# A change to a kernel

A Trainium2 kernel in raw Bass. Each change is traced through the code before it is run; then its result is given, and at the end why.

## The inputs

From the reference program:

~~~python
D_MODEL = 1024
BATCH = 1
SEQ = 1024
DEPTH = 1
CONV_WIDTH = 4
RMS_EPS = 1e-6
LRU_WIDTH = D_MODEL
LRU_HEADS = 16
LRU_HEAD_DIM = LRU_WIDTH // LRU_HEADS
LRU_C = 8.0
SSD_INNER = 2 * D_MODEL
SSD_HEAD_DIM = 64
SSD_HEADS = SSD_INNER // SSD_HEAD_DIM
SSD_GROUPS = 4
SSD_HEADS_PER_GROUP = SSD_HEADS // SSD_GROUPS
SSD_STATE = 128
SSD_CHUNK = 128
SSD_CONV_DIM = SSD_INNER + 2 * SSD_GROUPS * SSD_STATE
PEER_HEADS = 8
PEER_KEYS = 128
PEER_EXPERTS = PEER_KEYS * PEER_KEYS
PEER_TOPK = 16
PEER_QUERY_DIM = 256
PEER_HALF = PEER_QUERY_DIM // 2
PEER_TOKEN_BLOCK = 128
IN_DIM = LRU_WIDTH + SSD_INNER + SSD_CONV_DIM + SSD_HEADS + 2 * D_MODEL
kernel_name = 'hybrid_rglru_ssd_peer_block'
~~~

The reference program's inputs, by name, type and shape:

~~~text
x: float32 [1, 1024, 1024]
c: float32 [1, 1024]
w_ada: float32 [1, 1024, 6144]
b_ada: float32 [1, 6144]
norm_pre_mix: float32 [1, 1024]
norm_post_mix: float32 [1, 1024]
norm_pre_ffn: float32 [1, 1024]
norm_post_ffn: float32 [1, 1024]
w_in: float32 [1, 1024, 8224]
lru_conv_w: float32 [1, 4, 1024]
lru_conv_b: float32 [1, 1024]
lru_wa: float32 [1, 16, 64, 64]
lru_ba: float32 [1, 1024]
lru_wx: float32 [1, 16, 64, 64]
lru_bx: float32 [1, 1024]
lru_lambda: float32 [1, 1024]
ssd_conv_w: float32 [1, 4, 3072]
ssd_conv_b: float32 [1, 3072]
ssd_dt_bias: float32 [1, 32]
ssd_a_log: float32 [1, 32]
ssd_d: float32 [1, 32]
ssd_norm_w: float32 [1, 2048]
w_lru_out: float32 [1, 1024, 1024]
w_ssd_out: float32 [1, 2048, 1024]
w_o: float32 [1, 1024, 1024]
peer_wq: float32 [1, 1024, 2048]
peer_sub_keys: float32 [1, 8, 2, 128, 128]
peer_down: float32 [1, 16384, 1024]
peer_up: float32 [1, 16384, 1024]
~~~

## The kernel

This version passes the check below. Parts that the changes do not touch are left out, as marked.

~~~python
from contextlib import ExitStack
import concourse.bass as bass
from concourse import mybir
F32 = mybir.dt.float32
F32R = mybir.dt.float32r
BF16 = mybir.dt.bfloat16
U32 = mybir.dt.uint32
ALU = mybir.AluOpType
ACT = mybir.ActivationFunctionType
AX = mybir.AxisListType
P = 128
T = 1024
TB = T // P
TH = 512
D = 1024
# ... lines 16 to 29 left out
NA = 3
# ... lines 31 to 44 left out
class Machine:
    def __init__(self, nc, stack):
        self.nc, self.stack = nc, stack
        self.phase_sems = []
    def sb(self, stack, name, shape, dt=F32):
        return stack.enter_context(self.nc.sbuf_tensor(name, shape, dt))
    def ps(self, stack, name, shape, dt=F32):
        return stack.enter_context(self.nc.psum_tensor(name, shape, dt))
    def kept_sem(self, name):
        return self.stack.enter_context(self.nc.semaphore(name))
    def sem(self, name):
        self.phase_sems.append(self.nc.alloc_semaphore(name))
        return self.phase_sems[-1]
# ... lines 58 to 62 left out
def vectors_and_norm(m, inp, keep):
    nc = m.nc
    with ExitStack() as st:
# ... lines 66 to 120 left out
        with nc.Block() as block:
            @block.sync
            def _(sp):
# ... lines 124 to 137 left out
                for n in range(FIRST):
                    piece(n)
                    for t in (2 * n, 2 * n + 1):
                        sp.dma_start(x_in[:, t, :], inp["x"][0, t * P:(t + 1) * P, :]).then_inc(x_loaded[t // 2], 16)
                for g, (seg, norm) in enumerate(((2, "norm_post_mix"), (5, "norm_post_ffn"))):
                    sp.dma_start(gate_rows[:, g, :], inp["b_ada"][0, seg * D:(seg + 1) * D].partition_broadcast(P)
                                 ).then_inc(row_vecs_loaded, 16)
                    sp.dma_start(norm_rows[:, g, :], inp[norm][0].partition_broadcast(P)).then_inc(row_vecs_loaded, 16)
# ... lines 146 to 162 left out
            def _(act):
# ... lines 164 to 170 left out
                act.activation(std[:], ssq[:], ACT.Sqrt, bias=eps[:], scale=1.0 / D).then_inc(std_ready, 1)
                for n in range(TURNS):
                    k, half = divmod(n, 2)
                    act.wait_ge(full_ready, n + 1)
                    act.copy(hT[0][:, k, half * TH:(half + 1) * TH], h_full[:, n % 2, :]).then_inc(hi_ready, 1)
# ... lines 176 to 237 left out
            def _(pe):
# ... lines 239 to 263 left out
                pe.wait_ge(xn_ready, TB)
# ... lines 265 to 278 left out
def wait_from(eng, sem, value):
    if not isinstance(value, int) or value > 0:
        eng.wait_ge(sem, value)
# ... lines 282 to 284 left out
    for sem in sems:
# ... lines 286 to 288 left out
def project_in(m, inp, keep, scratch):
# ... lines 290 to 297 left out
    with ExitStack() as st:
# ... lines 299 to 328 left out
        exp_done, v_done, sqrt_done = m.sem("lru_exp_tanh"), m.sem("lru_v_done"), m.sem("lru_sqrt_done")
# ... lines 330 to 343 left out
        with nc.Block() as block:
            @block.sync
            def _(sp):
                sp.dma_start(dt_raw[:], inp["w_in"][0, :, COL_DT:COL_DT + SH].rearrange("(k p) n -> p k n", p=P)
                             ).then_inc(small_loaded, 16)
                sp.dma_start(dt_bias[:], inp["ssd_dt_bias"][0].partition_broadcast(P)).then_inc(small_loaded, 16)
                def load(col):
                    def body(i, u):
                        wait_from(sp, lo_done, i - 1)
                        sp.dma_start(w_raw[:, u], w_in(col, i)).then_inc(w_loaded[u], 16)
                    return body
# ... lines 355 to 365 left out
            def _(pool):
# ... lines 367 to 373 left out
                def cut(i, u, seg=0):
                    pool.wait_ge(w_loaded[u], of_buffer(i, u) + 16)
                    wait_from(pool, mm_done, i - 1)
                    alone(pool, pool_passed)
                    pool.tensor_copy(w_hi[:, u], w_raw[:, u]).then_inc(hi_done, 1)
                    pool.wait_ge(hi_done, i + 1)
                    pool.tensor_tensor(w_lo[:, u], w_raw[:, u], w_hi[:, u].bitcast(F32), ALU.subtract
                                       ).then_inc(lo_done, 1)
# ... lines 382 to 439 left out
            def _(act):
# ... lines 441 to 443 left out
                act.copy(fin[0:SH, 0, :], ps_g[0:SH].rearrange("p a b -> p (a b)")).then_inc(dt_done, 1)
# ... lines 445 to 450 left out
                def conv(i, u, seg):
                    act.wait_ge(mm_done, i + 1)
                    wait_from(act, conv_step, i * 4 - 4)
                    act.copy(pre[:, u, CW - 1:], ps[u][:].rearrange("p h n -> p (h n)")).then_inc(evac_done, 1)
                    if seg == 1:
# ... lines 456 to 459 left out
                        act.dma_start(scratch["xbc"][bass.ds((i - B_XBC) * P, P), :], fin[:, u]).then_inc(stored[u], 16)
# ... lines 461 to 468 left out
                def lru(j, q):
                    if q < 2:
                        act.wait_ge(lru_mm, j * 2 + q + 2)
                        if q == 0:
                            act.wait_ge(ix_done, j + 1)
                            act.wait_ge(exp_done, j * 2 + 1)
# ... lines 475 to 478 left out
                    if q == 1:
# ... lines 480 to 482 left out
                        act.activation(a_[:], r_[:], ACT.Exp, scale=sp_out[:, bass.ds(j, 1)]).then_inc(exp_done, 1)
                        act.activation(th[:], r_[:], ACT.Tanh, scale=sp_in[:, bass.ds(j, 1)]).then_inc(exp_done, 1)
# ... lines 485 to 487 left out
                    if q == 3:
                        act.wait_ge(scan_done, j + 2)
                        act.dma_start(scratch["y_lru"][bass.ds(j * P, P), :], hl[:]).then_inc(h_stored, 16)
# ... lines 491 to 498 left out
            def _(dve):
# ... lines 500 to 503 left out
                dve.tensor_tensor(sp_in[:, KD:].rearrange("p (t h) -> p t h", h=SH),
                                  ps_dt[:, 0:TB * SH].rearrange("p (t h) -> p t h", h=SH),
                                  dt_bias[:].unsqueeze(1).to_broadcast([P, TB, SH]), ALU.add).then_inc(sp_dve, 1)
# ... lines 507 to 545 left out
                with dve.Fori(0, KD) as j:
                    dve.wait_ge(exp_done, j * 2 + 3)
# ... lines 548 to 556 left out
def ssd(m, inp, keep, scratch):
# ... lines 558 to 564 left out
    with ExitStack() as st:
# ... lines 566 to 594 left out
        ps_s = m.ps(st, "p2_s", [P, 512])
        ps_y = m.ps(st, "p2_y", [P, 512])
        ps_q = m.ps(st, "p2_q", [P, 512])
        loaded = [m.sem(f"chunk_loaded{i}") for i in range(2)]
# ... lines 599 to 609 left out
        def heads(ap):
# ... lines 611 to 616 left out
        with nc.Block() as block:
            @block.sync
            def _(sp):
                sp.dma_start(a_row[:], inp["ssd_a_log"][0].partition_broadcast(P)).then_inc(rows_loaded, 16)
                sp.dma_start(d_row[:], inp["ssd_d"][0].partition_broadcast(P)).then_inc(rows_loaded, 16)
                def load(c, u):
                    wait_from(sp, yg_done, c * 4 - 4)
                    sp.dma_start(xbc[:, u], scratch["xbc"].rearrange("(k p) t -> p k t", p=P)[:, :, bass.ds(c * P, P)]
                                 ).then_inc(loaded[u], 16)
                    sp.dma_start(zc[:, u], scratch["z"].rearrange("(k p) t -> p k t", p=P)[:, :, bass.ds(c * P, P)]
                                 ).then_inc(loaded[u], 16)
# ... lines 628 to 668 left out
            def _(pe):
# ... lines 670 to 677 left out
                def turn(c, u, g):
                    n = c * 4 + g
                    if g == 0:
                        pe.wait_ge(loaded[u], of_buffer(c, u) * 2 + 32)
# ... lines 682 to 706 left out
                def multiply(c, u, g):
# ... lines 708 to 711 left out
                    pe.matmul(ps_s[:], bt[:, v], xdd[:, v], start=True, stop=True).then_inc(state_mm, 1)
# ... lines 713 to 749 left out
            def _(act):
# ... lines 751 to 757 left out
                def step(c, u, g):
# ... lines 759 to 762 left out
                    act.copy(xt[:, v], ps_x[:]).then_inc(xt_done, 1)
# ... lines 764 to 781 left out
                def keep_sum(c, g):
                    act.wait_ge(ss_done, c * 4 + g + 1)
                    alone(act, act_passed)
                    act.copy(token_slice(ss_all, g, 1, c).rearrange("p o t -> p (o t)"), ps_q[:, 0:P]).then_inc(ss_kept, 1)
# ... lines 786 to 790 left out
            def _(dve):
# ... lines 792 to 828 left out
                def add_state(c, u, g):
                    n = c * 4 + g
                    dve.wait_ge(state_mm, n + 1)
                    dve.tensor_tensor(state[:, g], state_dec[:], ps_s[:], ALU.add).then_inc(state_done, 1)
# ... lines 833 to 858 left out
def merge(m, inp, keep, scratch):
# ... lines 860 to 866 left out
    with ExitStack() as st:
# ... lines 868 to 887 left out
        def stages(eng, start, step, early=None):
# ... lines 889 to 900 left out
        with nc.Block() as block:
            @block.sync
            def _(sp):
# ... lines 904 to 910 left out
                def step(q, half, kind, gg, j):
# ... lines 912 to 915 left out
                    w = inp["w_lru_out"][0] if kind == 0 else inp["w_ssd_out"][0, (kind - 1) * D:kind * D, :]
# ... lines 917 to 922 left out
                    sp.dma_start(gates[:, j], scratch["gates"][bass.ds(n * P + min(kind, 1) * D, P),
                                                               half * TH:(half + 1) * TH]).then_inc(g_loaded[j], 16)
                    if q == STAGES - 2:
                        sp.dma_start(w_o[:, bass.ds(n, 1), :].rearrange("p o d -> p (o d)").bitcast(F32),
                                     inp["w_o"][0, bass.ds(n * P, P), :]).then_inc(w_o_loaded, 16)
                for n in range(KD):
                    sp.dma_start(first_raw[:, n], scratch["y_lru"][n * P:(n + 1) * P, 0:TH]).then_inc(first_loaded[n], 16)
# ... lines 930 to 942 left out
            def _(act):
                def high(q, n, j):
                    s = n + q * KD
                    half, kind = divmod(q, KINDS)
                    if isinstance(s, int):
                        act.wait_ge(first_loaded[n], 16)
                    elif kind == 0:
# ... lines 950 to 953 left out
                    src = first_raw[:, n] if isinstance(s, int) else y_raw[:, j]
                    act.copy(y_hi[q % 2][:, bass.ds(n, 1), :].rearrange("p o t -> p (o t)"), src).then_inc(y_hi_done, 1)
                def cut(q, half, kind, gg, j):
                    u, b = j % 2, gg * 4 + (q * KD + j)
                    act.wait_ge(w_loaded[u], (b - u) * 8 + 16)
                    act.wait_ge(mm_done, b + 1)
                    act.copy(w_hi[:, j], w_raw[:, u]).then_inc(hi_done, 1)
# ... lines 961 to 976 left out
                stages(act, start, step, early=cut)
            @block.vector
            def _(dve):
                ahead(dve, y_lo_done, part_done, by=4)
                ahead(dve, add_done)
                def low(q, n, j):
                    s = n + q * KD
                    at = lambda ap: ap[q % 2][:, bass.ds(n, 1), :].rearrange("p o t -> p (o t)")
                    src = first_raw[:, n] if isinstance(s, int) else y_raw[:, j]
# ... lines 986 to 1051 left out
def post_mix(m, inp, keep, scratch):
    nc = m.nc
    ident, mod, gate_rows = keep["ident"], keep["mod"], keep["gate_rows"]
    DH = D // 2
    with ExitStack() as st:
        mg = [m.sb(st, "merged_hi", [P, KD, T], F32R), keep["merged_lo"]]
        wo = [m.sb(st, "w_o_hi", [P, KD, D], F32R), keep["w_o"]]
        x_in = m.sb(st, "x_res", [P, 2, D])
        junk = m.sb(st, "pm_square", [P, D])
        x1 = m.sb(st, "x1_sb", [P, 2, D])
        xn = m.sb(st, "x1_normed", [P, D])
        h2 = m.sb(st, "h2_sb", [P, 2, KD, P])
        stat = m.sb(st, "pm_stat", [P, TB, 2, 3])
# ... lines 1065 to 1074 left out
        def slices():
            for n in range(2 * KD):
                which, k = n % 2, n // 2
                yield n, which, k
        def low(eng, which, k):
            hi, lo = (mg, wo)[which]
            eng.wait_ge(hi_done, 2 * k + which + 1)
            eng.tensor_tensor(lo[:, k, :], lo[:, k, :].bitcast(F32), hi[:, k, :].bitcast(F32), ALU.subtract
                              ).then_inc(lo_done[which], 1)
        with nc.Block() as block:
            @block.sync
            def _(sp):
                def load_x(t):
                    sp.dma_start(x_in[:, t % 2], inp["x"][0, t * P:(t + 1) * P, :]).then_inc(x_loaded[t % 2], 16)
                load_x(0)
                load_x(1)
                for t in range(TB):
                    sp.wait_ge(x1_done, t + 1)
                    sp.dma_start(scratch["x1"][t * P:(t + 1) * P, :], x1[:, t % 2]).then_inc(stored[t % 2], 16)
                    if t + 2 < TB:
                        load_x(t + 2)
                    sp.wait_ge(h2_done, KD * (t + 1))
                    sp.dma_start(scratch["h2"].rearrange("(k p) t -> p k t", p=P)[:, :, t * P:(t + 1) * P],
                                 h2[:, t % 2]).then_inc(h_stored[t % 2], 16)
                for u in range(2):
                    sp.wait_ge(stored[u], 8 * TB)
                    sp.wait_ge(h_stored[u], 8 * TB)
# ... lines 1102 to 1107 left out
            def _(act):
                act.wait_ge(eps_set, 1)
                for n, which, k in slices():
                    hi, lo = (mg, wo)[which]
                    act.copy(hi[:, k, :], lo[:, k, :].bitcast(F32)).then_inc(hi_done, 1)
                for t in range(TB):
                    for which in range(2):
                        s = 2 * t + which
                        if which == 0:
# ... lines 1117 to 1121 left out
                        act.activation(junk[:], src, ACT.Square, accum_out=stat[:, t, which, 0:1]).then_inc(ssq_done, 1)
                        act.wait_ge(ssq_done, s + 1)
                        act.activation(stat[:, t, which, 1:2], stat[:, t, which, 0:1], ACT.Sqrt, bias=eps[:],
                                       scale=1.0 / D).then_inc(std_done, 1)
# ... lines 1126 to 1132 left out
            def _(dve):
                for k in range(KD):
                    low(dve, 0, k)
                for t in range(TB):
                    for which in range(2):
                        dve.wait_ge(std_done, 2 * t + which + 1)
                        dve.reciprocal(stat[:, t, which, 2:3], stat[:, t, which, 1:2]).then_inc(rec_done, 1)
                        dve.wait_ge(rec_done, 2 * t + which + 1)
                        if which == 0:
# ... lines 1142 to 1154 left out
            def _(pe):
# ... lines 1156 to 1162 left out
                for t in range(TB):
                    if t >= 2:
                        pe.wait_ge(part_done, t - 1)
                    for half in range(2):
                        n = 0
                        for k in range(KD):
                            if t == 0 and half == 0:
                                for which in range(2):
                                    pe.wait_ge(lo_done[which], k + 1)
# ... lines 1172 to 1179 left out
                turn(TB - 1)
PH, PK, TOPK = 8, 128, 16
HP = 2 * PH
SEL_STEPS = 24
SCORES_READ = 6
def selection(m, st, tag):
    b = {}
    for name, shape, dt in (("scores", [P, 2, 2, PK], F32), ("scores_rest", [P, 2, PK], F32), ("top", [P, 2, TOPK], F32),
                            ("idx", [P, 2, TOPK], U32), ("idx_f", [P, 2, TOPK], F32),
                            ("cand", [P, TOPK, TOPK], F32), ("cand_rest", [P, TOPK, TOPK], F32),
                            ("cv", [P, 2, TOPK], F32), ("ci", [P, TOPK], U32), ("ij", [P, 2, TOPK], U32),
                            ("ij_f", [P, 2, TOPK], F32), ("neg_max", [P, 2], F32), ("hit", [P, 2, TOPK, TOPK], F32),
                            ("pick", [P, 2, 2, TOPK], F32),
                            ("exp", [P, 2, TOPK], F32), ("exp_sum", [P, 2], F32), ("inv", [P, 2], F32)):
        b[name] = m.sb(st, f"{tag}_{name}", shape, dt)
    return b
def select_keys(dve, b, step, n):
    sc, rest, top, idx = b["scores"][:, n % 2], b["scores_rest"], b["top"], b["idx"]
    def after(k):
        wait_from(dve, step, n * SEL_STEPS + k)
# ... lines 1200 to 1212 left out
    dve.tensor_tensor(b["cand"][:], top[:, 0].unsqueeze(2).to_broadcast([P, TOPK, TOPK]),
                      top[:, 1].unsqueeze(1).to_broadcast([P, TOPK, TOPK]), ALU.add).then_inc(step, 1)
def select_picks(dve, b, step, iota, n, keys):
    idx, cv = b["idx"], b["cv"][:, n % 2]
    def after(k):
        wait_from(dve, step, n * SEL_STEPS + k)
# ... lines 1219 to 1232 left out
    dve.tensor_scalar(b["ij"][:, 1], b["ci"][:], TOPK - 1, None, ALU.bitwise_and).then_inc(step, 1)
# ... lines 1234 to 1236 left out
    dve.tensor_tensor(b["hit"][:], b["ij_f"][:].unsqueeze(3).to_broadcast([P, 2, TOPK, TOPK]),
                      iota[:, 0:TOPK].unsqueeze(1).unsqueeze(1).to_broadcast([P, 2, TOPK, TOPK]), ALU.is_equal
                      ).then_inc(step, 1)
    after(22)
    dve.tensor_tensor(b["hit"][:], b["hit"][:], b["idx_f"][:].unsqueeze(2).to_broadcast([P, 2, TOPK, TOPK]),
# ... lines 1242 to 1244 left out
def select_act(act, b, step, exp_done, n):
    act.wait_ge(step, n * SEL_STEPS + 17)
    u = n % 2
    act.activation(b["exp"][:, u], b["cv"][:, u], ACT.Exp, bias=b["neg_max"][:, u:u + 1], accum_out=b["exp_sum"][:, u:u + 1]
                   ).then_inc(exp_done, 1)
def select_rows(dve, b, step, n, id_f, ids, named):
    dve.wait_ge(step, n * SEL_STEPS + 24)
    dve.scalar_tensor_tensor(id_f, b["pick"][:, n % 2, 0], float(PK), b["pick"][:, n % 2, 1], ALU.mult, ALU.add).then_inc(named[0], 1)
    dve.wait_ge(named[0], named[1])
    dve.tensor_copy(ids, id_f).then_inc(named[0], 1)
def select_weights(dve, b, exp_done, inv_done, n, weight, chosen):
    u = n % 2
    dve.wait_ge(exp_done, n + 1)
    dve.reciprocal(b["inv"][:, u:u + 1], b["exp_sum"][:, u:u + 1]).then_inc(inv_done, 1)
    dve.wait_ge(inv_done, n + 1)
    dve.tensor_scalar(weight, b["exp"][:, u], b["inv"][:, u:u + 1], None, ALU.mult).then_inc(chosen, 1)
def expert_keep(m, stack, keep):
    keep["chosen"] = m.sb(stack, "chosen", [P, 2, 3, P])
# ... lines 1263 to 1268 stand in the diff
    ident, h2, x_tok = keep["ident"], keep["h2T"], keep["x_tok"]
    row_f, row_g, row_ids, chosen, iota = (keep[n] for n in ("row_f", "row_g", "row_ids", "chosen", "iota_row"))
    with ExitStack() as st:
# ... lines 1272 to 1276 left out
        key_hi = m.sb(st, "keys_hi", [P, HP, P], F32R)
        key_lo = m.sb(st, "keys_lo", [P, HP, P], F32R)
        w_raw = m.sb(st, "wq_raw", [P, 2, KD, P])
        w_hi = m.sb(st, "wq_hi", [P, 2, KD, P], F32R)
# ... lines 1281 to 1293 stand in the diff
        keys_loaded, keys_turned, keys_cut = m.sem("keys_loaded"), m.sem("keys_turned"), m.sem("keys_cut")
        w_loaded = [m.sem(f"wq_loaded{i}") for i in range(2)]
        hi_done, lo_done = m.sem("wq_hi_done"), m.sem("wq_lo_done")
        q_mm, q_hi_done, q_lo_done = m.sem("q_mm"), m.sem("q_hi_done"), m.sem("q_lo_done")
        s_mm, s_kept, s_taken = m.sem("score_mm"), m.sem("scores_kept"), m.sem("scores_taken")
        s_stored = [m.sem(f"scores_stored{i}") for i in range(2)]
# ... lines 1300 to 1306 stand in the diff
                def load(n, u):
                    wait_from(sp, lo_done, n - 1)
                    sp.dma_start(w_raw[:, u], inp["peer_wq"][0, :, bass.ds(n * P, P)].rearrange("(k p) n -> p k n", p=P)
                                 ).then_inc(w_loaded[u], 16)
                    if isinstance(n, int) and n == 0:
                        for k in range(KD):
                            sp.dma_start(h_raw[:, k], scratch["h2"][k * P:(k + 1) * P, :]).then_inc(h_loaded[k], 16)
# ... lines 1314 to 1319 stand in the diff
                pool.wait_ge(iota_set, 1)
                pool.tensor_copy(iota[:], iota_i[:]).then_inc(iota_set, 1)
                for n in range(HP):
# ... lines 1323 to 1329 left out
            def _(pe):
# ... lines 1331 to 1347 left out
                def query(n, u):
                    pe.wait_ge(lo_done, n + 1)
                    wait_from(pe, q_lo_done, n - 1)
                    for half in range(2):
                        parts = ((h2a, 0, 0, TA), (h2, 0, TA, TH)) if half == 0 else ((h2, TH - TA, 0, TH),)
                        for k in range(KD):
                            if isinstance(n, int) and n == 0 and half == 0:
# ... lines 1355 to 1358 left out
                                                   start=(k == 0 and j == 0 and i == 0),
                                                   stop=(k == KD - 1 and j == 2), skip_group_check=True)
                    mm.then_inc(q_mm, 1)
                def scores(n):
                    pe.wait_ge(q_lo_done, n + 1)
                    wait_from(pe, s_kept, n)
                    wait_from(pe, s_taken, n)
                    for t in range(TB):
                        for j, (q, k) in enumerate(((q_hi, key_hi), (q_hi, key_lo), (q_lo, key_hi))):
                            mm = pe.matmul(ps_s[:, t, :], q[:, t * P:(t + 1) * P],
                                           k[:, bass.ds(n, 1), :].rearrange("p o k -> p (o k)"),
                                           start=(j == 0 and t % 4 == 0), stop=(j == 2), skip_group_check=True)
                    mm.then_inc(s_mm, 1)
                def tile(n, u):
                    query(n, u)
                    if isinstance(n, int) and n == 0:
                        turn_keys()
                    else:
                        scores(n - 1)
                pairs(pe, 0, HP, tile)
                scores(HP - 1)
            @block.scalar
            def _(act):
                for k in range(KD):
                    act.wait_ge(h_loaded[k], 16)
                    act.copy(h2a[0][:, k, :], h_raw[:, k, 0:TA]).then_inc(h_hi, 1)
                    act.copy(h2[0][:, k, :], h_raw[:, k, TA:]).then_inc(h_hi, 1)
                for r in range(2):
                    act.wait_ge(keys_turned, r + 1)
                    act.copy(key_hi[:, r * 8:r * 8 + 8, :], ps_k[:].rearrange("p a b c -> p (a b) c")).then_inc(keys_cut, 1)
                    act.wait_ge(keys_cut, 2 * r + 2)
                for a in range(NA):
                    act.wait_ge(x_turned, a + 1)
                    turned = ps_q2[:].rearrange("p a b -> p (a b)") if a % 2 else ps_k[:].rearrange("p a b c -> p (a b c)")
                    act.copy(x_tok[:, a], turned).then_inc(x_kept, 1)
                def keep_scores(n):
                    h, u = divmod(n, 2)
# ... lines 1396 to 1413 stand in the diff
                    wait_from(act, s_mm, n)
                    act.copy(q_hi[:], ps_qs[n % 2][:].rearrange("p a b -> p (a b)")).then_inc(q_hi_done, 1)
                cut(0)
                cut(1)
                keep_scores(0)
                for h in range(1, PH):
                    cut(h * 2)
                    keep_scores(h * 2 - 1)
# ... lines 1422 to 1431 stand in the diff
            def _(dve):
                for k in range(KD):
                    dve.wait_ge(h_hi, 2 * k + 2)
# ... lines 1435 to 1448 left out
                def choose(h, which):
                    n = number(h, which)
                    dve.wait_ge(s_taken, h * 2 + 2)
                    select_keys(dve, sel, step, n)
                    at = slice(h * TOPK, (h + 1) * TOPK)
                    if which == 0:
                        select_picks(dve, sel, step, iota, n, sel["pick"][:, n % 2])
                        select_rows(dve, sel, step, n, row_f[:, 0, at], row_ids[:, 0, at], (rows_named, 2 * h + 1))
                        select_weights(dve, sel, exp_done, inv_done, n, row_g[:, 0, at], head_chosen)
                    else:
                        select_picks(dve, sel, step, iota, n, chosen[:, 0, 1:3, at])
                        select_weights(dve, sel, exp_done, inv_done, n, chosen[:, 0, 0, at], head_chosen)
                q_low(0)
                q_low(1)
                for h in range(1, PH):
# ... lines 1464 to 1472 stand in the diff
PIECES = 8
def experts_down(m, inp, keep, scratch):
    nc = m.nc
# ... lines 1476 to 1478 left out
    GRANULES = TD // QB
    IN_TILE = WT // QB
    IN_BLOCK = P // QB
# ... lines 1482 to 1488 stand in the diff
        rows = m.sb(st, "down_rows", [P, RING, D])
        wt = [m.sb(st, "weights_out", [P, E1, WT]),
              keep["y_acc"][:].rearrange("p a (e t) -> p (a e) t", t=WT)]
# ... lines 1492 to 1502 stand in the diff
        u_done = [m.sem(f"u_done{half}") for half in range(2)]
        gelu_done = [m.sem(f"gelu_done{half}") for half in range(2)]
        gu_stored = [m.sem(f"gelu_stored{i}") for i in range(2)]
        step, exp_done, inv_done = m.sem("d_sel_step"), m.sem("d_sel_exp"), m.sem("d_sel_inv")
# ... lines 1507 to 1510 left out
        far_done, first_ready, second_ready = m.sem("first_distance_done"), m.sem("first_ready"), m.sem("second_ready")
        w_mm, w_kept = m.sem("weights_mm"), m.sem("weights_kept")
        w_stored = [m.sem(f"weights_stored{i}") for i in range(2)]
# ... lines 1514 to 1520 stand in the diff
        W_FIRST, W_TILES = 12, 110
        def granules_of(n):
            at = lambda t: max(0, min(GRANULES, GRANULES * (t - W_FIRST) // W_TILES))
# ... lines 1524 to 1541 left out
        with nc.Block() as block:
            @block.sync
            def _(sp):
                def load(n):
                    if n >= 2:
                        sp.wait_ge(turned, n - 1)
                    sp.dma_start(raw[:, n % 2], down[n]).then_inc(loaded[n % 2], 16)
                def load_scores(n):
                    b, h = heads[n]
# ... lines 1551 to 1559 stand in the diff
                            load(n)
                    if s + 1 < HEADS:
                        load_scores(s + 1)
                for r in range(2):
                    sp.wait_ge(gu_stored[r], 16 * (E1 // 2))
                    sp.wait_ge(w_stored[r], 16 * PIECES * len(range(r, TD // WT, 2)))
            @block.gpsimd
# ... lines 1567 to 1573 stand in the diff
                    pool.indirect_dma_start(out=rows[:, c % RING, :], out_offset=None, in_=inp["peer_down"][0],
                                            in_offset=bass.IndirectOffsetOnAxis(ap=row_ids[:, a, k:k + 1], axis=0)
                                            ).then_inc(rows_loaded[c % RING], 16)
            @block.tensor
            def _(pe):
                def turn(n):
                    pe.wait_ge(loaded[n % 2], 16 * (n // 2 + 1))
                    for k in range(KD):
                        mm = pe.transpose(ps_d[n % 2][:, k, :], raw[:, n % 2, k * P:(k + 1) * P], ident[:])
# ... lines 1583 to 1595 left out
                def turn_picks(w):
                    pe.wait_ge(head_chosen, max(i for i, (b, h) in enumerate(heads) if b == NA + w) + 1)
# ... lines 1598 to 1625 left out
            def _(act):
                def cut(n):
                    act.wait_ge(turned, n + 1)
                    if n >= 3:
                        act.wait_ge(u_done[1], n - 2)
                    act.copy(d_hi[:, n % 3], ps_d[n % 2][:]).then_inc(hi_done, 1)
# ... lines 1632 to 1637 left out
                def store(n):
                    for half in range(2):
                        act.wait_ge(gelu_done[half], n + 1)
                    act.dma_start(scratch["gu"][n], gu[:, n % 2]).then_inc(gu_stored[n % 2], 16)
# ... lines 1642 to 1656 left out
                def keep_weights(g):
# ... lines 1658 to 1661 left out
                    act.copy(wt[tile % 2][:, :, at * QB:(at + 1) * QB], ps_w[g % 2][:].rearrange("p t e -> p e t")
                             ).then_inc(w_kept, 1)
                def store_weights(tile, piece):
                    act.wait_ge(w_kept, (tile + 1) * IN_TILE)
                    part = slice(piece * PE1, (piece + 1) * PE1)
                    act.dma_start(scratch["w"][part, :, tile * WT:(tile + 1) * WT].rearrange("e p t -> p e t"),
                                  wt[tile % 2][:, part, :]).then_inc(w_stored[tile % 2], 16)
                cut(0)
                cut(1)
                for n in range(E1):
                    gelu(n, 0)
                    if n + 2 < E1:
                        cut(n + 2)
# ... lines 1675 to 1680 left out
                    for head in ended_in(n):
                        select_act(act, sel, step, exp_done, head)
# ... lines 1683 to 1685 left out
            def _(dve):
# ... lines 1687 to 1697 left out
                def keys_of(n):
                    b, h = heads[n]
                    at = slice(h * TOPK, (h + 1) * TOPK)
                    return sel["pick"][:, n % 2] if b < NA else chosen[:, (b - NA) % 2, 1:3, at]
                def name_rows(n):
                    b, h = heads[n]
                    at = slice(h * TOPK, (h + 1) * TOPK)
                    if b < NA:
                        select_rows(dve, sel, step, n, row_f[:, b, at], row_ids[:, b, at],
                                    (rows_named, 2 * fetched_heads.index((b, h)) + 1))
                def choose(n):
                    b, h = heads[n]
                    at = slice(h * TOPK, (h + 1) * TOPK)
                    select_weights(dve, sel, exp_done, inv_done, n,
                                   row_g[:, b, at] if b < NA else chosen[:, (b - NA) % 2, 0, at], head_chosen)
# ... lines 1713 to 1731 left out
                for n in range(E1):
# ... lines 1733 to 1738 left out
                    for head in ended_in(n - 1):
                        choose(head)
                    for c in todo[len(todo) // 2:]:
                        dot(c)
                    if s < HEADS and not odd:
                        dve.wait_ge(s_loaded[s % 2], 16 * (s // 2 + 1))
                        select_keys(dve, sel, step, s)
                    if s < HEADS and odd:
                        select_picks(dve, sel, step, iota, s, keys_of(s))
# ... lines 1748 to 1750 left out
GT = 4
QUADS = P // 4
def experts_up(m, inp, keep, scratch, out):
# ... lines 1754 to 1757 left out
    GROUPS = E1 // GT
    SLOTS = 2 * ND
    BANKS = SLOTS // 2
    FINISH = (*range(NA - 1), *range(NA, TB - 2), NA - 1, TB - 2, TB - 1)
    SETS = 2 if NA > 2 else 1
    SPREADS = 2 * NA
    with ExitStack() as st:
        up_raw = m.sb(st, "up_raw", [P, 2, D])
        gu = m.sb(st, "gelu_in", [P, 2, TD])
        w = m.sb(st, "weights_in", [P, 2, TD])
        g_hi = m.sb(st, "coef_hi", [P, 2, GT, TD], F32R)
        g_lo = m.sb(st, "coef_lo", [P, 2, GT, TD], F32R)
        up_hi = m.sb(st, "up_hi", [P, 2, GT, D], F32R)
        up_lo = m.sb(st, "up_lo", [P, 2, GT, D], F32R)
        rows = m.sb(st, "up_rows", [P, SETS, 4, D])
# ... lines 1773 to 1779 left out
        stat = m.sb(st, "y_stat", [P, TB, 3])
# ... lines 1781 to 1794 left out
        rows_loaded = [[m.sem(f"up_rows_loaded{i}{j}") for j in range(4)] for i in range(SETS)]
        spread_ready, quad_done, rows_kept = m.sem("row_spread_ready"), m.sem("row_quad_done"), m.sem("row_sums_kept")
        up = inp["peer_up"][0].rearrange("(e p) d -> e p d", p=P)
        with nc.Block() as block:
            @block.sync
            def _(sp):
                for n in range(E1):
# ... lines 1802 to 1807 left out
                    sp.dma_start(gu[:, u], scratch["gu"][n]).then_inc(gu_loaded[u], 16)
                    sp.dma_start(w[:, u], scratch["w"][n]).then_inc(w_loaded[u], 16)
                sp.wait_ge(up_lo_done, E1)
                for i, t in enumerate(FINISH):
                    if i >= 2:
                        sp.wait_ge(summed, i - 1)
                    sp.dma_start(x1[:, i % 2], scratch["x1"][t * P:(t + 1) * P, :]).then_inc(x1_loaded[i % 2], 16)
# ... lines 1815 to 1819 left out
                sp.wait_ge(summed, TB)
                sp.dma_start(out[0, b * P:(b + 1) * P, :], acc[:, b, :]).then_inc(out_stored, 16)
                sp.wait_ge(out_stored, 16 * TB)
            @block.gpsimd
            def _(pool):
                pool.memset(eps[:], EPS).then_inc(eps_set, 1)
                def fetch(n):
                    a, i = divmod(n, QUADS)
                    if n == 0:
                        pool.wait_ge(ids_ready, 1)
                    if n >= SETS:
                        pool.wait_ge(quad_done, n - SETS + 1)
                    for j in range(4):
                        t = j * QUADS + i
                        pool.indirect_dma_start(out=rows[:, n % SETS, j, :], out_offset=None, in_=inp["peer_up"][0],
                                                in_offset=bass.IndirectOffsetOnAxis(ap=ids_t[:, a, t:t + 1], axis=0)
                                                ).then_inc(rows_loaded[n % SETS][j], 16)
                def cut(g, j):
                    n, u = g * GT + j, j % 2
# ... lines 1839 to 1848 stand in the diff
                    fetch(n)
                    cut(g, 1)
                    cut(g, 2)
                    if NA > 2:
                        fetch(n + 1)
                    cut(g, 3)
                    fetch(n + NA - 1)
                for n in range((GROUPS - 1) * NA + SETS, GROUPS * NA):
                    fetch(n)
            @block.scalar
            def _(act):
                act.activation(coef[:], row_u[:], ACT.Gelu).then_inc(row_gelu, 1)
                def keep_rows(a):
                    act.wait_ge(quad_done, QUADS * (a + 1))
                    act.copy(acc[:, a, :], ps_r[:].rearrange("p a b -> p (a b)")).then_inc(rows_kept, 1)
                for g in range(GROUPS):
# ... lines 1865 to 1867 left out
                    for j in range(GT):
                        n, u = g * GT + j, j % 2
                        loads = 16 * (n // 2 + 1)
                        act.wait_ge(up_loaded[u], loads)
                        act.copy(up_hi[:, v, j, :], up_raw[:, u]).then_inc(up_hi_done, 1)
                        act.wait_ge(coef_ready, n + 1)
                        act.copy(g_hi[:, v, j, :], gu[:, u]).then_inc(g_hi_done, 1)
# ... lines 1875 to 1879 left out
                square = gu[:].rearrange("p a t -> p (a t)")[:, 0:D]
                act.wait_ge(g_lo_done, GROUPS * GT)
                for i, t in enumerate(FINISH):
# ... lines 1883 to 1892 left out
                    act.activation(stat[:, t, 1:2], stat[:, t, 0:1], ACT.Sqrt, bias=eps[:], scale=1.0 / D).then_inc(std, 1)
            @block.vector
            def _(dve):
# ... lines 1896 to 1914 left out
                def coefs(g, j):
                    n, v, u = g * GT + j, g % 2, j % 2
# ... lines 1917 to 1931 left out
                for g in range(GROUPS):
                    for j in range(GT):
# ... lines 1934 to 1936 left out
                        for s in range(j * SLOTS // GT, (j + 1) * SLOTS // GT):
# ... lines 1938 to 1951 left out
                for s in range(SLOTS):
                    add(GROUPS - 1, s)
                    while done < TB and FINISH[done] < NA - 1:
                        finish(done)
                        done += 1
                    if s % 2 and s // 2 and done < TB - 3:
                        finish(done)
                        done += 1
                while done < TB:
# ... lines 1961 to 1963 left out
            def _(pe):
# ... lines 1965 to 1972 left out
                def quad(n):
# ... lines 1974 to 1976 left out
                    for j in range(4):
                        pe.wait_ge(rows_loaded[n % SETS][j], 16 * (n // SETS + 1))
                    for half in range(2):
                        for j in range(4):
                            mm = pe.matmul(ps_r[j * 32:(j + 1) * 32, half, :], spread[:, n % SPREADS, j, :],
                                           rows[:, n % SETS, j, half * TH:(half + 1) * TH], start=(n % QUADS == 0),
                                           stop=(n % QUADS == QUADS - 1), skip_group_check=True)
                    mm.then_inc(quad_done, 1)
                def first_group():
                    for base in (0, BANKS):
                        for j in range(GT):
# ... lines 1988 to 1990 left out
                            elif j < NA:
                                quad(j)
                            for s in range(base, base + BANKS):
# ... lines 1994 to 1996 left out
                                for n, (a, b) in enumerate(((g_hi, up_hi), (g_hi, up_lo), (g_lo, up_hi))):
                                    mm = pe.matmul(ps_y[s % BANKS][:], a[:, 0, j, t * P:(t + 1) * P],
                                                   b[:, 0, j, half * TH:(half + 1) * TH],
                                                   start=(j == 0 and n == 0), stop=(j == GT - 1 and n == 2))
                                if j == GT - 1:
                                    mm.then_inc(y_mm, 1)
                first_group()
                for g in range(1, GROUPS):
                    v = g % 2
                    pe.wait_ge(g_lo_done, g * GT + GT)
                    pe.wait_ge(up_lo_done, g * GT + GT)
                    for s in range(SLOTS):
# ... lines 2009 to 2014 left out
                        for j in range(GT):
                            for a, b in ((g_hi, up_hi), (g_hi, up_lo), (g_lo, up_hi)):
                                mm = pe.matmul(ps_y[s % BANKS][:], a[:, v, j, t * P:(t + 1) * P],
                                               b[:, v, j, half * TH:(half + 1) * TH],
                                               start=(n == 0), stop=(n == 3 * GT - 1))
                                n += 1
                        mm.then_inc(y_mm, 1)
def build(nc, inp, out):
    scratch = {}
    for name, shape in (("xbc", [XBC, T]), ("z", [SI, T]), ("gates", [2 * D, T]), ("y_lru", [D, T]), ("y_ssd", [SI, T]),
                        ("x1", [T, D]), ("h2", [D, T]), ("scores", [TB * PH, P, 2, PK]), ("gu", [E1, P, TD]),
                        ("w", [E1, P, TD])):
        scratch[name] = nc.dram_tensor(f"scratch_{name}", shape, F32, kind="Internal").ap()
    with ExitStack() as stack:
        m = Machine(nc, stack)
        keep = {
            "ident": m.sb(stack, "ident", [P, P]),
            "mod": m.sb(stack, "mod", [P, 4, KD]),
            "gate_rows": m.sb(stack, "gate_rows", [P, 2, D]),
            "pool_passed": m.kept_sem("pool_passed"),
            "act_passed": m.kept_sem("act_passed"),
            "dve_passed": m.kept_sem("dve_passed"),
            "consts_ready": m.kept_sem("consts_ready"),
        }
        with ExitStack() as mix:
# ... lines 2040 to 2043 left out
            keep["sp_in"] = m.sb(mix, "softplus_in", [P, KD + TB * SH])
            keep["sp_out"] = m.sb(mix, "softplus_out", [P, KD + TB * SH])
            with ExitStack() as project:
                keep["hT"] = [m.sb(project, "hT_hi", [P, KD, T], F32R), m.sb(project, "hT_lo", [P, KD, T], F32R)]
                vectors_and_norm(m, inp, keep)
                m.end_phase()
                project_in(m, inp, keep, scratch)
                m.end_phase()
            keep["y_squares"] = m.sb(mix, "y_squares", [P, SG, T])
            ssd(m, inp, keep, scratch)
            m.end_phase()
            with ExitStack() as merged:
                keep["merged_lo"] = m.sb(merged, "merged_lo", [P, KD, T], F32R)
                keep["merged"] = keep["merged_lo"][:].bitcast(F32)
                keep["w_o"] = m.sb(merged, "w_o_lo", [P, KD, D], F32R)
                merge(m, inp, keep, scratch)
                m.end_phase()
                post_mix(m, inp, keep, scratch)
                m.end_phase()
        keep["y_acc"] = m.sb(stack, "y_acc", [P, TB, D])
        keep["iota_row"] = m.sb(stack, "iota_row", [P, P])
        keep["row_f"] = m.sb(stack, "row_f", [P, NA, P])
        keep["row_g"] = m.sb(stack, "row_weight", [P, NA, P])
        keep["row_u"] = m.sb(stack, "row_u", [P, NA, P])
        with ExitStack() as picks:
            expert_keep(m, picks, keep)
            queries(m, inp, keep, scratch)
            m.end_phase()
            experts_down(m, inp, keep, scratch)
            m.end_phase()
        experts_up(m, inp, keep, scratch, out)
_INS = ["x", "c", "w_ada", "b_ada", "norm_pre_mix", "norm_post_mix", "norm_pre_ffn", "norm_post_ffn", "w_in",
        "lru_conv_w", "lru_conv_b", "lru_wa", "lru_ba", "lru_wx", "lru_bx", "lru_lambda", "ssd_conv_w", "ssd_conv_b",
        "ssd_dt_bias", "ssd_a_log", "ssd_d", "ssd_norm_w", "w_lru_out", "w_ssd_out", "w_o", "peer_wq",
        "peer_sub_keys", "peer_down", "peer_up"]
_OUTS = [((1, T, D), "float32")]
def kernel(**inputs):
# ... lines 2081 to 2085 left out
    arrays, inp = {}, {}
    for name in _INS:
        a = _np.ascontiguousarray(inputs[name])
        arrays[f"in_{name}_dram"] = a
        inp[name] = nc.dram_tensor(f"in_{name}_dram", a.shape, _mybir.dt.from_np(a.dtype), kind="ExternalInput").ap()
    shape, dtype = _OUTS[0]
    out = nc.dram_tensor("out_0_dram", shape, _mybir.dt.from_np(_np.dtype(dtype)), kind="ExternalOutput").ap()
    build(nc, inp, out)
    r = _run(nc, [arrays], core_ids=[0])
    return r.results[0]["out_0_dram"]
~~~

## The check

Each version is built for the chip and then run in the instruction-level simulator with its race detector on. The run must end, and the outputs must be finite and agree with the reference within bounds. A version can fail by a data race, a semaphore race, a deadlock, NaN or inf, wrong values, a read of memory that it has not written, or a refusal by the build. The simulator fills memory that was never written with NaN and refuses most reads of bytes that still belong to an earlier tile.

## Change 1, to the kernel above

~~~diff
--- before.py
+++ after.py
@@ -1263,6 +1263,9 @@
     keep["h2T"] = [m.sb(stack, "h2T_hi", [P, KD, TD], F32R), m.sb(stack, "h2T_lo", [P, KD, TD], F32R)]
     keep["x_tok"] = m.sb(stack, "x_tok_rows", [P, NA, D])
     keep["row_ids"] = m.sb(stack, "row_ids", [P, NA, P], U32)
+    keep["sel"] = selection(m, stack, "sel")
+    keep["down_raw"] = m.sb(stack, "down_raw", [P, 2, D])
+    keep["down_loaded"] = [m.kept_sem(f"down_loaded{i}") for i in range(2)]
 EARLY = 7
 def queries(m, inp, keep, scratch):
     nc = m.nc
@@ -1281,13 +1284,13 @@
         w_lo = m.sb(st, "wq_lo", [P, 2, KD, P], F32R)
         q_hi = m.sb(st, "q_hi", [P, T], F32R)
         q_lo = m.sb(st, "q_lo", [P, T], F32R)
-        score = m.sb(st, "scores", [P, 2, TB - 1, PK])
+        score = m.sb(st, "scores", [P, 2, TB, PK])
         ps_q = m.ps(st, "p4_q", [P, 2, TH])
         ps_q2 = m.ps(st, "p4_q2", [P, 2, TH])
         ps_s = m.ps(st, "p4_s", [P, TB, PK])
         ps_k = m.ps(st, "p4_k", [P, 2, 4, P])
         ps_qs = (ps_q, ps_q2)
-        sel = selection(m, st, "query_sel")
+        sel = keep["sel"]
         h_loaded = [m.sem(f"h2_loaded{i}") for i in range(KD)]
         h_hi, h_lo = m.sem("h2_hi_done"), m.sem("h2_lo_done")
         x_turned, x_kept = m.sem("x_tok_turned"), m.sem("x_tok_kept")
@@ -1300,7 +1303,7 @@
         step, exp_done, inv_done = m.sem("q_sel_step"), m.sem("q_sel_exp"), m.sem("q_sel_inv")
         rows_named, head_chosen = m.sem("q_rows_named"), m.sem("q_head_chosen")
         def number(h, which):
-            return 2 * h + which if h < EARLY else EARLY + h
+            return 2 * h + which
         with nc.Block() as block:
             @block.sync
             def _(sp):
@@ -1314,6 +1317,9 @@
                         sp.dma_start(keys[:], inp["peer_sub_keys"][0].rearrange("h p k d -> k (h p) d")
                                      ).then_inc(keys_loaded, 16)
                 pairs(sp, 0, HP, load)
+                for n in range(2):
+                    sp.dma_start(keep["down_raw"][:, n], inp["peer_down"][0, n * P:(n + 1) * P, :]
+                                 ).then_inc(keep["down_loaded"][n], 16)
             @block.gpsimd
             def _(pool):
                 pool.iota(iota_i[:], pattern=[[1, P]], base=0, channel_multiplier=0).then_inc(iota_set, 1)
@@ -1396,18 +1402,16 @@
                     act.wait_ge(s_mm, n + 1)
                     if n >= 2:
                         act.wait_ge(s_stored[u], 16 * (n // 2))
-                    act.copy(score[:, u], ps_s[:, 1:, :]).then_inc(s_kept, 1)
+                    act.copy(score[:, u], ps_s[:]).then_inc(s_kept, 1)
                     if h >= 1:
                         act.wait_ge(step, number(h - 1, 0) * SEL_STEPS + SCORES_READ)
                     if h >= 1 and h < EARLY:
                         act.wait_ge(step, number(h - 1, 1) * SEL_STEPS + SCORES_READ)
                     if h < EARLY:
                         act.copy(sel["scores"][:, number(h, 1) % 2, u], ps_s[:, NA, :])
-                    elif number(h, 0) >= 2:
-                        act.wait_ge(step, (number(h, 0) - 2) * SEL_STEPS + SCORES_READ)
-                    act.copy(sel["scores"][:, number(h, 0) % 2, u], ps_s[:, 0, :]).then_inc(s_taken, 1)
+                        act.copy(sel["scores"][:, number(h, 0) % 2, u], ps_s[:, 0, :]).then_inc(s_taken, 1)
                     act.wait_ge(s_kept, n + 1)
-                    act.dma_start(scratch["scores"].rearrange("(b h) t p k -> t b h p k", h=PH)[:, 1:, h:h + 1, u, :]
+                    act.dma_start(scratch["scores"].rearrange("(b h) t p k -> t b h p k", h=PH)[:, :, h:h + 1, u, :]
                                   .rearrange("t b o k -> t (b o) k"), score[:, u]).then_inc(s_stored[u], 16)
                 def cut(n):
                     act.wait_ge(q_mm, n + 1)
@@ -1422,10 +1426,8 @@
                     cut(h * 2 + 1)
                     select_act(act, sel, step, exp_done, number(h - 1, 0))
                     keep_scores(h * 2)
-                    if h - 1 < EARLY:
-                        select_act(act, sel, step, exp_done, number(h - 1, 1))
+                    select_act(act, sel, step, exp_done, number(h - 1, 1))
                 keep_scores(HP - 1)
-                select_act(act, sel, step, exp_done, number(PH - 1, 0))
                 for u in range(2):
                     act.wait_ge(s_stored[u], 8 * HP)
             @block.vector
@@ -1464,9 +1466,7 @@
                     q_low(h * 2)
                     choose(h - 1, 0)
                     q_low(h * 2 + 1)
-                    if h - 1 < EARLY:
-                        choose(h - 1, 1)
-                choose(PH - 1, 0)
+                    choose(h - 1, 1)
 RING = 4
 QB = 4
 WT = 64
@@ -1482,7 +1482,7 @@
     PE1 = E1 // PIECES
     junk = keep["gate_rows"][:, 0, :]
     with ExitStack() as st:
-        raw = m.sb(st, "down_raw", [P, 2, D])
+        raw = keep["down_raw"]
         d_hi = m.sb(st, "downT_hi", [P, 3, KD, P], F32R)
         d_lo = m.sb(st, "downT_lo", [P, 3, KD, P], F32R)
         gu = m.sb(st, "gelu_out", [P, 2, TD])
@@ -1492,11 +1492,11 @@
         picks = m.sb(st, "picks_turned_sb", [P, 2, 4, P])
         a_ = m.sb(st, "first_weighted", [P, 2, QB, P])
         b_ = m.sb(st, "hit_second", [P, 2, QB, P])
-        sel = selection(m, st, "down_sel")
+        sel = keep["sel"]
         ps_d = [m.ps(st, f"p5_down{i}", [P, KD, P]) for i in range(2)]
         ps_u = [m.ps(st, f"p5_u{half}", [P, TH]) for half in range(2)]
         ps_w = [m.ps(st, f"p5_w{i}", [P, QB, P]) for i in range(2)]
-        loaded = [m.sem(f"down_loaded{i}") for i in range(2)]
+        loaded = keep["down_loaded"]
         s_loaded = [m.sem(f"scores_loaded{i}") for i in range(2)]
         turned = m.sem("down_turned")
         hi_done, lo_done = m.sem("down_hi_done"), m.sem("down_lo_done")
@@ -1514,7 +1514,7 @@
         down = inp["peer_down"][0].rearrange("(e p) d -> e p d", p=P)
         def block_heads(b):
             return [(b, h) for h in range(PH)]
-        heads = [(NA, h) for h in range(EARLY, PH)] + block_heads(NA + 1) + block_heads(1) + [
+        heads = [(b, h) for h in range(EARLY, PH) for b in (NA, 0)] + block_heads(NA + 1) + block_heads(1) + [
             x for b in range(NA + 2, TB) for x in block_heads(b)] + [x for a in range(2, NA) for x in block_heads(a)]
         fetched_heads = [x for x in heads if x[0] < NA]
         HEADS = len(heads)
@@ -1551,9 +1551,7 @@
                     if n >= 2:
                         sp.wait_ge(step, (n - 2) * SEL_STEPS + SCORES_READ)
                     sp.dma_start(sel["scores"][:, n % 2], scratch["scores"][b * PH + h]).then_inc(s_loaded[n % 2], 16)
-                load(0)
                 load_scores(0)
-                load(1)
                 for s in range(STEPS):
                     for n in (2 * s + 2, 2 * s + 3):
                         if n < E1:
@@ -1567,7 +1565,7 @@
             def _(pool):
                 for c in range(TA):
                     a, k = divmod(c, P)
-                    if a and k % TOPK == 0:
+                    if k % TOPK == 0 and (a, k // TOPK) in fetched_heads:
                         pool.wait_ge(rows_named, 2 * fetched_heads.index((a, k // TOPK)) + 2)
                     if c >= RING:
                         pool.wait_ge(dot_done, c - RING + 1)
@@ -1839,10 +1837,13 @@
                     pool.wait_ge(up_hi_done, n + 1)
                     pool.tensor_tensor(up_lo[:, g % 2, j, :], up_raw[:, u], up_hi[:, g % 2, j, :].bitcast(F32),
                                        ALU.subtract).then_inc(up_lo_done, 1)
-                for n in range(SETS):
+                cut(0, 0)
+                cut(0, 1)
+                fetch(0)
+                cut(0, 2)
+                cut(0, 3)
+                for n in range(1, SETS):
                     fetch(n)
-                for j in range(GT):
-                    cut(0, j)
                 for g in range(1, GROUPS):
                     n = (g - 1) * NA + SETS
                     cut(g, 0)
~~~

### Trace

1. The diff, hunk by hunk.
- `expert_keep`: `sel`, `down_raw` [P,2,D] and two kept semaphores `down_loaded0/1` now live across `queries` and `experts_down`.
- `queries` tiles: `score` grows from TB-1 to TB blocks, and `sel` is the kept one.
- `number(h, which)` becomes `2 * h + which` for every h.
- Queue sp in `queries`: two added DMAs fill `down_raw` halves 0 and 1.
- `keep_scores`: the copy and the store take all 8 blocks; the copy of block 0 into `sel["scores"]`, with its `.then_inc(s_taken, 1)`, moves under `if h < EARLY`; the `elif` wait goes.
- act and dve loops: the last head's `select_act` and `choose` go, and the guards on h-1 go.
- `experts_down`: `raw`, `sel` and `loaded` come from `keep`; `heads` starts with (3,7), (0,7); `load(0)` and `load(1)` go; the pool wait now covers (0,7).
- `experts_up`: pool runs cuts 0 and 1, fetch(0), cuts 2 and 3, then fetch(1).

2. Space in `queries`, as this phase grows by 8192 + 1024 bytes.
- Outer tiles: ident 512, mod 128, gate_rows 8192, y_acc 32768, iota_row 512, row_f/g/u 4608: 46720.
- Kept picks: chosen 3072, h2T 40960 (TD = 640), x_tok 12288, row_ids 1536, down_raw 8192.
- `sel`: 2048 + 1024 + 3·128 + 2·1024 + 128 + 64 + 2·128 + 8 + 2048 + 256 + 128 + 16 = 8408.
- Picks come to 74456, running total 121176.
- Printed phase tiles: keys_hi/lo 16384, the three wq tiles 24576, q_hi/lo 8192, score 8192: 57344. Total 178520.
- Lines 1272 to 1276 are left out. If they hold h2a (24576), keys (8192) and iota_i (512), the total is 211800, against about 208 KiB (212992) usable per the Trainium skill's SBUF page. `h_raw` (32768) would not fit as a separate tile even before the change, so it must be a view of other storage. A refusal is not shown. In `experts_down` the same bytes only move from the phase to `keep`.

3. Prefetch of `down_raw`. Do the added DMAs have a legal target and a matching count? Each moves [128,1024] fp32 from HBM to SBUF on sp. `down_loaded[n]` reaches 16. In the next phase `turn(0)` and `turn(1)` wait for `16 * (n // 2 + 1)` = 16. `turn(2)` waits for 32, after `load(2)`, which waits `turned >= 1`. The semaphores come from `kept_sem`, so they are not in `phase_sems`. The rows `n * P:(n + 1) * P` are what `down[n]` names. This closes on the wait in `turn`.

4. Numbers and steps. For h = 0..6 `number` gives 0..13 as before. On dve, the loop h = 1..7 chooses heads 0..6 for both blocks: 14 selections, 0 to 13. On act, `select_act` runs for the same numbers in order 0,1,...,13, so `exp_done` reaches 14 and `inv_done` keeps the pattern n + 1. Head 7 of blocks 0 and 3 goes to `experts_down`.

5. The full store. `score[:, u]` is [P,8,PK], and the DRAM side for `[:, :, h:h + 1, u, :]` gives 8 blocks: the shapes agree. Reuse of slot u waits for `s_stored[u] >= 16 * (n // 2)`: n = 2 gives 16, n = 14 gives 112. `scratch["scores"]` at 0*8+7 is written by n = 14 and 15, so `load_scores` for (0,7) has data. The final wait 8·16 = 128 per slot matches eight stores.

6. Who raises `s_taken` now? The line is `act.copy(sel["scores"][:, number(h, 0) % 2, u], ps_s[:, 0, :]).then_inc(s_taken, 1)`, now inside `if h < EARLY`, with EARLY = 7. By hand:
- n = 0: h = 0, increment to 1.
- n = 7: h = 3, increment to 8.
- n = 13: h = 6, increment to 14.
- n = 14: h = 7, branch skipped, stays 14.
- n = 15: h = 7, skipped, would stay 14.
Previously the increment stood outside the branch and the count reached 16.

7. Who waits on `s_taken`?
- dve, `dve.wait_ge(s_taken, h * 2 + 2)` in `choose`: the largest h is now 6, so 14. Met.
- pe, `wait_from(pe, s_taken, n)` in `scores(n)`, not touched by the diff. `pairs(pe, 0, HP, tile)` ends with tile(15), which calls scores(14): `s_taken >= 14` and `s_kept >= 14` are met by keep_scores(0..13).
- After it comes `scores(HP - 1)`, a Python int 15. `wait_from` emits `pe.wait_ge(s_taken, 15)`, because 15 > 0.
Could `s_kept` replace it? It is a separate wait: keep_scores(14) raises it to 15, but the `s_taken` wait still stands at 14.

8. Can any later instruction supply the fifteenth increment? act goes on after keep_scores(14) to select_act(13), then `keep_scores(HP - 1)`, whose first line is `act.wait_ge(s_mm, n + 1)` = 16. `s_mm` gets its sixteenth increment only from the last matmul of scores(15), behind pe's blocked wait. Even if act ran on, n = 15 has h = 7 and raises nothing. No other printed line increments `s_taken`; the passing code's 16 increments exactly served 16 trips. pe and act stop for ever.

9. Could something fail before that point? For h < 7 the buffer slots, waits and order in `keep_scores` equal the old ones: `number(h-1,0)*24+6` guards one scores slot and `number(h-1,1)*24+6` the other. At h = 7 nothing is written to `sel["scores"]`. The `ps_s` copy at n = 14 waits for scores(14)'s `s_mm` increment. No race appears here.

10. Remaining places, briefly. In `experts_down`, `fetched_heads` starts with (0,7) at index 0, so pool at c = 112 waits `rows_named >= 2`, matching the `2 * index + 1` plus one more increment in `select_rows`. For c < 112 the ids were named in `queries`, before the phase ended. The schedule of `dot` is left out. In `experts_up`, pool's cuts 0 and 1 before fetch(0) wait on `up_hi_done`, raised by act from loads; the fetches keep order 0, 1 and each waits only for `ids_ready` or `quad_done`. No cycle is visible in the printed lines, though these phases are never reached.

11. Weighing. The space sum is near the limit but fits on plausible hidden tiles. The `s_taken` count of 14 against a wait for 15 in scores(15) is certain on every schedule: the forecast is a deadlock in `queries`, with pe on `s_taken` and act on `s_mm`.

Verdict before the run: it deadlocks (chance of passing: 2 in 100).

### Result

The version deadlocked.

~~~text
DeadlockException: Deadlock detected!
simulate(): machine quiescent with 40 timeline(s) still parked — deadlock:
  core 0 I-10180: parked on SemWait { wait: SyncWait { sync_type: semaphore, id: 131, ant_name: Some("scores_taken"), wait_mode: sem_ge_imm, wait_value: Some(15), wait_reg: None }, receive_overhead_ns: 29 }
  core 0 I-
~~~

## Trying a fix

Steps 6 to 8 found it: `scores_taken` with `wait_value: Some(15)` is pe's wait in `scores(HP - 1)`, while the moved increment ends at 14. The message is cut at its second entry. Clamping this wait suffices, since `s_kept` covers trip 14's only `ps_s` read.

~~~diff
--- before.py
+++ after.py
@@ -1369,5 +1369,5 @@
                     pe.wait_ge(q_lo_done, n + 1)
                     wait_from(pe, s_kept, n)
-                    wait_from(pe, s_taken, n)
+                    wait_from(pe, s_taken, min(n, 2 * EARLY) if isinstance(n, int) else n)
                     for t in range(TB):
                         for j, (q, k) in enumerate(((q_hi, key_hi), (q_hi, key_lo), (q_lo, key_hi))):
~~~

For n = 15 pe now waits for 14 takes and 15 kept copies. At head 7 the copy into `score` is the only reader of `ps_s`, so no read is left unguarded. Earlier trips keep their waits, and space is unchanged. The remaining risk lies in later phases that have not yet run: `heads` grew from 49 to 50, so block 2's rows are named later, near an unprinted `dot` schedule. A pass is likelier than not. Chance of passing: 75 in 100.

The patched version passed the check.

The run confirms the clamp: the program ends with right values, and the doubt about the later phases is closed for the simulator; it was not run on a chip. The patch cures the fault and gives up no overlap or part of the change: only the wait after the loop is lowered, and `s_kept` still guards `ps_s`. No other printed wait needs mending, as `choose` asks for at most 14.

## Why change 1 failed

The deciding rule is arithmetic in the code: a wait above the total of all increments on its semaphore never passes. Before the change, the increment stood outside the branch, so every trip of `keep_scores` raised `s_taken`. A chip would hang as well (not run); the Trainium skill's page on debugging hangs names unsatisfiable semaphore waits as a cause.

The trace in hindsight. The forecast was right; steps 6 to 8 decided it and hold. The printed part of the message shows pe's wait for 15; act's wait on `s_mm` follows from the code and is not in that part. Step 2 rested on left-out tiles for its 211800 bytes; since the program was built and simulated, the space doubt is settled. Step 10 left the `dot` schedule open, and the deadlocked run settled nothing about how the later phases run. The patched run closed that doubt in the simulator.

To carry over. When an instruction that carries an increment moves under a condition, count its increments over all trips and compare the total with every wait on that semaphore, on every engine, including waits the diff does not touch and the last call after the loop.
